# A change to a kernel

A Trainium2 kernel in Tile for eight cores. Each change is traced through the code before it is run; then its result is given, and at the end why.

## The inputs

From the reference program:

~~~python
D_MODEL = 1024
BATCH = 1
SEQ = 512
DEPTH = 1
GRID_W = 64
N_META = 16
NA_HEADS = 8
NA_HEAD_DIM = 64
NA_WIN_ROWS = 8
NA_WIN_COLS = 16
DIFF_HEADS = 4
DIFF_HEAD_DIM = 64
NA_WIDTH = NA_HEADS * NA_HEAD_DIM
DIFF_WIDTH = DIFF_HEADS * 2 * DIFF_HEAD_DIM
N_BRANCH = 2
IN_SPLITS = (NA_WIDTH, NA_WIDTH, NA_WIDTH, DIFF_WIDTH, DIFF_WIDTH, DIFF_WIDTH, D_MODEL, D_MODEL)
IN_COLS = sum(IN_SPLITS)
D_FF = -(-(8 * D_MODEL) // (3 * 256)) * 256
Q_BLOCK = 128
ROPE_THETA = 10000.0
NORM_EPS = 1e-6
SUBLN_EPS = 1e-5
kernel_name = "hybrid_natten_diffattn_gated_block"
_drawn_inputs = setup_float32
def setup_float32(seed: int = 0) -> dict:
    key = jax.random.key(0)
    ks = jax.random.split(key, 20)
    f32 = jnp.float32
    def nrm(k, shape, scale):
        return jax.random.normal(k, shape, f32) * scale
    return {
        "x": nrm(ks[0], (BATCH, SEQ, D_MODEL), 1.0),
        "meta_tokens": nrm(ks[1], (N_META, D_MODEL), 1.0),
        "mix_norm": 1.0 + nrm(ks[2], (DEPTH, D_MODEL), 0.02),
        "w_in": nrm(ks[3], (DEPTH, D_MODEL, IN_COLS), D_MODEL ** -0.5),
        "na_rpb": nrm(ks[4], (DEPTH, NA_HEADS, 2 * NA_WIN_ROWS - 1, 2 * NA_WIN_COLS - 1), 0.1),
        "lambda_q1": nrm(ks[5], (DEPTH, DIFF_HEAD_DIM), 0.1),
        "lambda_k1": nrm(ks[6], (DEPTH, DIFF_HEAD_DIM), 0.1),
        "lambda_q2": nrm(ks[7], (DEPTH, DIFF_HEAD_DIM), 0.1),
        "lambda_k2": nrm(ks[8], (DEPTH, DIFF_HEAD_DIM), 0.1),
        "diff_subln": 1.0 + nrm(ks[9], (DEPTH, 2 * DIFF_HEAD_DIM), 0.02),
        "w_na_out": nrm(ks[10], (DEPTH, NA_WIDTH, D_MODEL), NA_WIDTH ** -0.5),
        "w_diff_out": nrm(ks[11], (DEPTH, DIFF_WIDTH, D_MODEL), DIFF_WIDTH ** -0.5),
        "w_o": nrm(ks[12], (DEPTH, D_MODEL, D_MODEL), D_MODEL ** -0.5),
        "ffn_norm": 1.0 + nrm(ks[13], (DEPTH, D_MODEL), 0.02),
        "w_gate": nrm(ks[14], (DEPTH, D_MODEL, D_FF), D_MODEL ** -0.5),
        "w_up": nrm(ks[15], (DEPTH, D_MODEL, D_FF), D_MODEL ** -0.5),
        "w_down": nrm(ks[16], (DEPTH, D_FF, D_MODEL), D_FF ** -0.5),
        "final_norm": 1.0 + nrm(ks[17], (D_MODEL,), 0.02),
    }
def setup_float32(seed=0):
    import zlib
    import numpy as np
    out = dict(_drawn_inputs(seed))
    spreads = {}
    factors = {'mix_norm': 3.299,
     'na_rpb': 8.0,
     'lambda_q1': 8.0,
     'lambda_k2': 3.286,
     'diff_subln': 5.661,
     'ffn_norm': 3.968,
     'final_norm': 2.868}
    for name, (base, spread) in spreads.items():
        noise = np.random.default_rng([zlib.crc32(name.encode()), seed]).standard_normal(out[name].shape)
        drawn = base * np.exp(spread * noise) if base else spread * noise
        out[name] = __import__('jax').numpy.asarray(drawn.astype(out[name].dtype))
    for name, factor in factors.items():
        out[name] = (out[name] * factor).astype(out[name].dtype)
    return out
def setup_inputs():
    return {k: jnp.asarray(v).astype(jnp.bfloat16) for k, v in setup_float32(0).items()}
~~~

## The kernel

This version passes the check below.

~~~python
import numpy as np
import ml_dtypes
import concourse.bass as bass
from concourse import mybir
BF = mybir.dt.bfloat16
FH = mybir.dt.float16
F32 = mybir.dt.float32
OP = mybir.AluOpType
AF = mybir.ActivationFunctionType
AX = mybir.AxisListType
COMPUTE = {mybir.EngineType.PE, mybir.EngineType.Activation, mybir.EngineType.DVE, mybir.EngineType.Pool, mybir.EngineType.SP}
GROUPS = [list(range(8))]
ALL = ("core_a", "core_b", "hbm")
PARTS = [(0, 16), (16, 32), (48, 16)]
BAND = [0, 1, 3, 4]
ORDER = """
hv1:D pk0:P0 hv2:D hv0:D hv3:D pq0:P1 hv4:D hv5:G prm:P0 pk1:P hv6:D rbv:D hv7:D rlm:D pcol:P1 c16:D pmk:P2 rc:A pq1:P c16m:D uvk:D c16q:D pdk:P0
uvq:D pe0:P3 kD:D pdq:P0 pe1:P qD:A sd01:P1 kN:D sd00:P0 bias2:G vm:P2 md01:D qN:D ed01:A v2:P1 bias0:G md00:D cvm:A sd10:P1 cv2:A lamA:D v3:P0
ed00:A bias1:G md10:D lamE:A v1:P3 cv3:A lamB:D ed10:A vx:G rd00:D rd01:D sd11:P0 np0:D cv1:A v0:P2 rd10:D md11:D np1:A pgs:P1 nd0:D cv0:A pmn:P0
g0a:P3 gall:A ed11:A kNm:D td0:P1 sn2:P2 rd11:D cd0:A nd1:D sn3:P1 mn2:D td1:P0 mn3:D en2:A sn0:P0 cd1:A nn2:D sn1:P2 mn0:D en3:A g0b:P mn1:D en0:A
po:P1 nn3:D en1:A nn0:D tn3:P0 osq:A nn1:D tn2:P2 cn3:A g0c:P cn2:D od:A pss:P0 tn0:P2 rs:D tn1:P1 pow:G cn0:D g0d:P cn1:A g1a:P0 dg2:D gt0:D pon:P2
th0:A prb:P1 maN0:D g1b:P rg0:G maD:D maN1:A g1c:P ra:G g1d:P gt1:D pd0:P3 napG:G napD:D th1:A pd1:P1 m20:D pn0:P2 rg1:G pn1:P0 m10:D mm0:D m11:D
pxa:P1 m21:D mm1:D pxb:P
"""
WARM = "0"
KIND = [0, 1, 1, 2]
def input_shard_spec():
    return {
        "x": (None, ALL, None),
        "na_rpb": (None, ALL, None, None),
        "w_gate": (None, None, ALL),
        "w_up": (None, None, ALL),
        "w_down": (None, ALL, None),
    }
def _consts():
    half = 32
    inv = 10000.0 ** (-np.arange(half, dtype=np.float64) / half)
    grid = 16 + np.arange(512).reshape(8, 8, 8).transpose(1, 0, 2).reshape(512)
    pos = np.concatenate([grid, np.arange(16)])
    ang = pos[None, :] * inv[:, None]
    c = np.concatenate([np.cos(ang)] * 4, 0)
    s = np.concatenate([np.sin(ang), -np.sin(ang)] * 2, 0)
    kk = np.stack([c, s], 1)
    eye = np.eye(128)
    perm = np.zeros((128, 128))
    perm[np.arange(128), np.arange(128) ^ 32] = 1.0
    tabh = np.concatenate([eye, perm], 1).astype(np.float16)
    ropek = kk.reshape(128, 1056).astype(np.float16)
    p = 127 - np.arange(128)
    qq = 8 * (p // 64) + p % 8
    m = np.zeros((128, 2, 3, 32))
    for y, (j, b) in enumerate([(0, 0), (1, 8), (3, 32)]):
        qc = 16 * j + qq
        cs = np.clip(qc - 8, 0, 48)
        kc = b + np.arange(32)
        ok = (kc[None, :] >= cs[:, None]) & (kc[None, :] < cs[:, None] + 16)
        m[:, 0, y] = ok
        m[:, 1, y] = np.where(ok, 0.0, -1e30)
    tabb = np.concatenate([eye, eye[::-1], m.reshape(128, 192), np.kron(np.eye(32), np.ones((4, 4)))], 1).astype(ml_dtypes.bfloat16)
    return tabh, ropek, tabb
def kernel(tc, ins, outs):
    nc = tc.nc
    tabh_np, ropek_np, tabb_np = _consts()
    tabh_d = nc.inline_tensor(tabh_np, name="tabh")
    ropek_d = nc.inline_tensor(ropek_np, name="ropek")
    tabb_d = nc.inline_tensor(tabb_np, name="tabb")
    x = ins["x"][0]
    w_in = ins["w_in"][0].rearrange("(k p) c -> p k c", p=128)
    def kp(ap):
        return ap.rearrange("(k p) c -> p k c", p=128)
    with tc.sbuf_pool(name="main", bufs=1) as P, tc.tile_pool(name="scr", bufs=1, space=bass.MemoryType.DRAM) as D:
        hg = [P.tile([128, 4, 8, 64], FH, name=f"hg{h}") for h in range(2)]
        rb = P.tile([128, 8, 64], FH, name="rb")
        rg = [P.tile([128, 8, 64], FH, name=f"rg{i}") for i in range(2)]
        ra = P.tile([128, 8, 64], FH, name="ra")
        xh = [P.tile([128, 8, 8, T], FH, name=f"xh{p}") for p, (o, T) in enumerate(PARTS)]
        r2 = P.tile([128, 8, 64], FH, name="r2")
        yr = [P.tile([128, 8, 8, T], BF, name=f"yr{p}") for p, (o, T) in enumerate(PARTS)]
        oa = [P.tile([4 * T, 8, 256], BF, name=f"oa{p}") for p, (o, T) in enumerate(PARTS)]
        identt = P.tile([128, 128], BF, name="ident_s")
        tabb = P.tile([128, 448], BF, name="tabb_s")
        xl = P.tile([64, 1024], BF, name="xl")
        xm = P.tile([16, 1024], BF, name="xm")
        gv = P.tile([17, 128], BF, name="gv")
        z = P.tile([16, 64], BF, name="z")
        zd = D.tile([16, 64], BF, name="zd")
        tabh = P.tile([128, 256], FH, name="tabh_s")
        ropek = P.tile([128, 2, 528], FH, name="ropek_s")
        wn = P.tile([128, 8, 128], BF, name="wn")
        wk = P.tile([128, 8, 128], BF, name="wk")
        wq = P.tile([128, 8, 128], BF, name="wq")
        wv = P.tile([128, 8, 192], BF, name="wv")
        wga = P.tile([128, 8, 256], BF, name="wga")
        bz = P.tile([128, 8, 64], BF, name="bz")
        lamv = P.tile([128, 4, 64], BF, name="lamv")
        wna = P.tile([128, 4, 1024], BF, name="wna")
        wdf = P.tile([128, 4, 1024], BF, name="wdf")
        wo = P.tile([128, 8, 1024], BF, name="wo")
        wg = P.tile([128, 8, 352], BF, name="wg")
        wu = P.tile([128, 8, 352], BF, name="wu")
        wd = P.tile([128, 3, 1024], BF, name="wd")
        nc.gpsimd.memset(identt[:], 1.0)
        nc.gpsimd.affine_select(identt[:], identt[:], [[1, 128]], OP.is_equal, 0.0, base=0, channel_multiplier=-1)
        nc.scalar.dma_start(out=xl[:], in_=x)
        nc.scalar.dma_start(out=gv[0:8], in_=ins["mix_norm"][0].rearrange("(k p) -> k p", p=128))
        nc.scalar.dma_start(out=xm[:], in_=ins["meta_tokens"][:, :])
        dum = P.tile([128, 1], F32, name="dum")
        nc.vector.memset(dum[:], 0.0)
        nc.scalar.activation(dum[:], dum[:], AF.Exp)
        pid = nc.sync.partition_id()
        hd = (pid // 2) * 128
        nc.gpsimd.memset(z[:], 0.0)
        nc.gpsimd.dma_start(out=z[0:15, 16:47], in_=ins["na_rpb"][0, 0])
        nc.sync.dma_start(out=wk[:], in_=w_in[:, :, bass.ds(hd + 2048, 128)])
        nc.sync.dma_start(out=wq[:], in_=w_in[:, :, bass.ds(hd + 1536, 128)])
        nc.sync.dma_start(out=zd[:], in_=z[:])
        zap = zd[:]
        grow = P.tile([128, 256], BF, name="grow")
        def late_loads():
            nc.sync.dma_start(out=ropek[:].rearrange("p a t -> p (a t)"), in_=ropek_d[:, :])
            nc.sync.dma_start(out=tabh[:], in_=tabh_d[:, :])
            nc.sync.dma_start(out=wn[:, :, 0:64], in_=w_in[:, :, bass.ds(pid * 64, 64)])
            nc.sync.dma_start(out=wn[:, :, 64:128], in_=w_in[:, :, bass.ds(pid * 64 + 512, 64)])
            nc.sync.dma_start(out=wv[:, :, 64:192], in_=w_in[:, :, bass.ds(hd + 2560, 128)])
            nc.sync.dma_start(out=wv[:, :, 0:64], in_=w_in[:, :, bass.ds(pid * 64 + 1024, 64)])
            nc.sync.dma_start(out=tabb[:], in_=tabb_d[:, 128:576])
            for a in range(2):
                src = bass.AP(tensor=zap.tensor, offset=zap.offset + 8 * a, ap=[[64, 8], [1, 8], [1, 512]])
                nc.sync.dma_start(out=bz[64 * a:64 * a + 64].rearrange("p a b -> p (a b)"), in_=src)
            nc.sync.dma_start(out=wga[:], in_=w_in[:, :, bass.ds(pid * 256 + 3072, 256)])
            for i, n in enumerate(["lambda_q1", "lambda_q2", "lambda_k1", "lambda_k2"]):
                nc.sync.dma_start(out=lamv[:, i, :], in_=ins[n][0:1, :].to_broadcast([128, 64]))
            nc.sync.dma_start(out=gv[16:17], in_=ins["diff_subln"][0:1, :])
            nc.sync.dma_start(out=gv[8:16], in_=ins["ffn_norm"][0].rearrange("(k p) -> k p", p=128))
            nc.sync.dma_start(out=wdf[:], in_=kp(ins["w_diff_out"][0]))
            nc.sync.dma_start(out=wna[:], in_=kp(ins["w_na_out"][0]))
            nc.sync.dma_start(out=wo[:, 0:8:2], in_=kp(ins["w_o"][0])[:, 0:8:2])
            nc.sync.dma_start(out=wo[:, 1:8:2], in_=kp(ins["w_o"][0])[:, 1:8:2])
            nc.sync.dma_start(out=wg[:, 0:4], in_=kp(ins["w_gate"][0])[:, 0:4])
        def loads_after_attention():
            nc.sync.dma_start(out=wg[:, 4:8], in_=kp(ins["w_gate"][0])[:, 4:8])
        def loads_after_gate1():
            nc.sync.dma_start(out=wu[:], in_=kp(ins["w_up"][0]))
        def loads_after_merge():
            nc.sync.dma_start(out=wd[:, 0:2], in_=kp(ins["w_down"][0][0:256]))
            nc.sync.dma_start(out=wd[0:96, 2], in_=ins["w_down"][0][256:352])
            fn = ins["final_norm"][0:1024]
            nc.sync.dma_start(out=grow[:], in_=bass.AP(tensor=fn.tensor, offset=fn.offset, ap=[[0, 32], [256, 4], [1, 256]]))
        identb = identt[:]
        flip = tabb[:, 0:128]
        mask = tabb[:, 128:320].rearrange("p (a y c) -> p a y c", a=2, y=3)
        identh = tabh[:, 0:128]
        permh = tabh[:, 128:256]
        mhalf = P.tile([128, 2], F32, name="mhalf")
        nc.vector.memset(mhalf[:], -0.5)
        onesb = P.tile([128, 512], BF, name="onesb")
        nc.vector.memset(onesb[:], 1.0)
        onesh = P.tile([128, 128], FH, name="onesh")
        nc.vector.memset(onesh[:], 1.0)
        pn = [P.tile([128, 384], FH, name=f"pn{t}") for t in range(4)]
        pa = [P.tile([128, 640], FH, name=f"pa{t}") for t in range(2)]
        vxt = [P.tile([128, 64], FH, name=f"vxt{j}") for j in range(2)]
        vtm = P.tile([128, 192], FH, name="vtm")
        nc.gpsimd.memset(vtm[:], 0.0)
        for t in range(4):
            o = 64 * (BAND[t] % 2)
            if o:
                nc.gpsimd.memset(pn[t][:, 0:o], 0.0)
                nc.gpsimd.memset(vxt[t - 1][:], 0.0)
            nc.gpsimd.memset(pn[t][:, 272 + o:384], 0.0)
        for t in range(2):
            nc.gpsimd.memset(pa[t][:, 528:640], 0.0)
        va = P.tile([128, 4, 192], FH, name="va")
        mg = [P.tile([128, 8, 64], FH, name=f"mg{i}") for i in range(2)]
        ma = P.tile([128, 8, 64], FH, name="ma")
        hl = P.tile([128, 8, 64], FH, name="hl")
        hm = P.tile([128, 8, 16], FH, name="hm")
        qN = P.tile([64, 512], FH, name="qN")
        kN = P.tile([64, 528], FH, name="kN")
        qD = P.tile([128, 256], FH, name="qD")
        kD = P.tile([128, 528], FH, name="kD")
        xT = P.tile([128, 8, 64], BF, name="xT")
        x1 = [P.tile([128, 8, T], BF, name=f"x1{p}") for p, (o, T) in enumerate(PARTS)]
        xg = [P.tile([128, 8, T], FH, name=f"xg{p}") for p, (o, T) in enumerate(PARTS)]
        rall = P.tile([64, 2], F32, name="rall")
        nc.vector.memset(rall[:], 1.0)
        nlam = P.tile([128, 1], F32, name="nlam")
        gall = P.tile([128, 17], F32, name="gall")
        gmix = P.tile([128, 8], FH, name="gmix")
        fold = P.tile([128, 128], F32, name="fold")
        shared = [hg[0], hg[1], rb, ra, rg[0], rg[1], r2] + xh + yr + oa
        with tc.collective(replica_groups=GROUPS, sems=17, shared_outs=[t[:] for t in shared]) as cc:
            def flat(ap):
                n = len(ap.shape)
                return ap if n == 3 else ap.rearrange("p s a f -> p s (a f)")
            def gather(i, dst, src, pat="R p f -> S p R f"):
                inc = cc.remote_dma_broadcast_einops(dst, src, remote_sem=cc.sems[i], repeat=pat)
                cc.wait_inc(cc.sems[i], inc, acquire=[dst])
            def a2a(i, dst, src):
                inc = cc.remote_dma_broadcast_einops(flat(dst), flat(src), remote_sem=cc.sems[i], rearrange="R P S F -> S P R F")
                cc.wait_inc(cc.sems[i], inc, acquire=[dst])
            with tc.manual_schedule(engines=COMPUTE), tc.psum_pool(name="ps1", bufs=4) as PS, tc.sbuf_pool(name="w1", bufs=2) as W:
                warm = PS.tile([128, 512], F32, tag="sd1", name="warm", bufs=1)
                def dummy(n, w=512):
                    for i in range(n):
                        nc.tensor.matmul(warm[:, 0:w], onesb[:, 0:128], onesb[:, 0:w], start=True, stop=True)
                vpar = nc.vector.partition_id() % 2
                dummy(4)
                dummy(2, 128)
                pgm = PS.tile([128, 8], BF, tag="mm0", name="pgm", bufs=1)
                nc.tensor.transpose(pgm[:], gv[0:8, :], identb[0:8, 0:8])
                nc.vector.tensor_copy(gmix[:], pgm[:])
                tp = PS.tile([128, 8, 64], BF, tag="mm1", name="tp", bufs=1)
                for k in range(8):
                    nc.tensor.transpose(tp[:, k, :], xl[:, 128 * k:128 * k + 128], identb[0:64, 0:64])
                dummy(4)
                for h in range(2):
                    sl = slice(4 * h, 4 * h + 4)
                    nc.vector.tensor_tensor(hl[:, sl], tp[:, sl], gmix[:, sl].unsqueeze(2).to_broadcast([128, 4, 64]), OP.mult)
                    gather(h, hg[h][:], hl[:, sl], "R p k f -> S p k R f")
                junk = W.tile([64, 1024], BF, tag="junk", name="junk")
                nc.scalar.activation(junk[:], xl[:], AF.Square, accum_out=rall[:, 0:1])
                dgl = W.tile([64, 80], FH, tag="dg", name="dgl")
                rl = P.tile([128, 80], FH, name="rl")
                prl = PS.tile([128, 64], F32, tag="mm2", name="prl", bufs=1)
                rm = rl[:, 64:80]
                def row_rms(n, i, lo, hi, pr):
                    r = rall[0:n, i:i + 1]
                    nc.vector.tensor_scalar(r, r, 1.0 / 1024, 1e-6, OP.mult, OP.add)
                    nc.gpsimd.tensor_tensor(r, r, mhalf[0:n, 0:1], OP.pow)
                    nc.vector.tensor_scalar(dgl[0:n, lo:hi], identb[0:n, 0:n], r, None, OP.mult)
                    nc.tensor.matmul(pr[:], onesh[0:n, :], dgl[0:n, lo:hi], start=True, stop=True)
                    nc.vector.tensor_copy(rl[:, lo:hi], pr[:])
                row_rms(64, 0, 0, 64, prl)
                gather(2, rb[:], rl[:, 0:64])
                nc.vector.tensor_copy(ropek[0:1, 0, 0:1], rl[0:1, 0:1])
                late_loads()
                dummy(4)
                ppar = nc.tensor.partition_id() % 2
                tpm = PS.tile([128, 8, 16], BF, tag="mm3", name="tpm", bufs=1)
                for k in range(8):
                    nc.tensor.transpose(tpm[:, k, :], xm[:, 128 * k:128 * k + 128], identb[0:16, 0:16])
                nc.vector.tensor_tensor(hm[:], tpm[:], gmix[:].unsqueeze(2).to_broadcast([128, 8, 16]), OP.mult)
                junk2 = W.tile([16, 1024], BF, tag="junk", name="junk2")
                nc.scalar.activation(junk2[:], xm[:], AF.Square, accum_out=rall[0:16, 1:2])
                r = rall[0:16, 1:2]
                nc.vector.tensor_scalar(r, r, 1.0 / 1024, 1e-6, OP.mult, OP.add)
                nc.gpsimd.tensor_tensor(r, r, mhalf[0:16, 0:1], OP.pow)
                nc.vector.tensor_scalar(dgl[0:16, 64:80], identb[0:16, 0:16], r, None, OP.mult)
                nc.scalar.copy(xT[:], tp[:])
                hv = P.tile([128, 8, 512], FH, name="hv")
                rbv = P.tile([128, 512], FH, name="rbv")
                def blocks(ap):
                    return ap.rearrange("p r (b c) -> p b r c", c=8)
                def hs(k):
                    return blocks(hg[k // 4][:, k % 4])
                bt = P.tile([128, 3, 4, 8, 8], BF, name="bt")
                def bias(y, eng):
                    o = [16, 8, 0][y]
                    bv = bt[:, y].rearrange("p b r c -> p r b c")
                    mv = [mask[:, i, y].rearrange("p (b c) -> p b c", b=4).unsqueeze(1).to_broadcast([128, 8, 4, 8]) for i in range(2)]
                    eng.tensor_tensor(bv, bz[:, :, o:o + 32].rearrange("p r (b c) -> p r b c", b=4), mv[0], OP.mult)
                    eng.tensor_tensor(bv, bv, mv[1], OP.add)
                rbf = rbv[:]
                rbq = rbv[:].rearrange("p (g c) -> p g c", c=8)
                e0 = identb[:, 0:1]
                st = {}
                ops = {}
                rc = W.tile([128, 8], F32, tag="rc", name="rc")
                c16 = W.tile([128, 528], FH, tag="c16", name="c16")
                uvk = W.tile([128, 2, 528], FH, tag="uvk", name="uvk")
                c16q = W.tile([128, 256], FH, tag="c16q", name="c16q")
                uvq = W.tile([128, 2, 256], FH, tag="uvq", name="uvq")
                ptn = P.tile([128, 4, 3, 128], FH, name="ptn")
                ptd = P.tile([128, 5, 2, 128], FH, name="ptd")
                osq = W.tile([128, 256], BF, tag="osq", name="osq")
                od = W.tile([128, 256], F32, tag="od", name="od")
                rs = W.tile([128, 2], F32, tag="rs", name="rs")
                dg2 = W.tile([128, 2, 128], FH, tag="dg2", name="dg2")
                lprod = W.tile([128, 2, 64], F32, tag="lp", name="lprod")
                lsum = W.tile([128, 2], F32, tag="ls", name="lsum")
                def b4(ap, c=8):
                    return ap.rearrange("p (b r c) -> p b r c", b=8, c=c)
                def op(f):
                    ops[f.__name__] = f
                    return f
                def copy(e, out, in_, scale=None):
                    if scale is None:
                        (nc.scalar.copy if e == "A" else nc.vector.tensor_copy)(out, in_)
                    elif e == "A":
                        nc.scalar.activation(out, in_, AF.Copy, scale=scale)
                    else:
                        nc.vector.tensor_scalar(out, in_, scale, None, OP.mult)
                def psum(shape, dtype, name, tag="mm"):
                    st[name] = PS.tile(shape, dtype, tag=tag + st.get("slot", "0"), name=name, bufs=1)
                    return st[name]
                def small(name):
                    return W.tile([128, 1], F32, tag=name, name=name, bufs=8)
                for k in range(8):
                    ops[f"hv{k}"] = lambda e, k=k: (nc.gpsimd if e == "G" else nc.vector).tensor_copy(b4(hv[:, k]), hs(k))
                ops["prm"] = lambda e: nc.tensor.matmul(psum([128, 16], F32, "prm", "sd")[:], onesh[0:16, :], dgl[0:16, 64:80], start=True, stop=True)
                ops["rlm"] = lambda e: copy(e, rm, st["prm"][:])
                ops["rbv"] = lambda e: (nc.gpsimd if e == "G" else nc.vector).tensor_copy(b4(rbv[:]), blocks(rb[:]))
                @op
                def lamA(e):
                    nc.vector.tensor_tensor(lprod[:], lamv[:, 0:2, :], lamv[:, 2:4, :], OP.mult)
                    nc.vector.reduce_sum(lsum[:], lprod[:], axis=AX.X)
                ops["lamE"] = lambda e: nc.scalar.activation(lsum[:], lsum[:], AF.Exp)
                @op
                def lamB(e):
                    nc.vector.tensor_tensor(nlam[:], lsum[:, 1:2], lsum[:, 0:1], OP.subtract)
                    nc.vector.tensor_scalar(nlam[:], nlam[:], -0.2, None, OP.add)
                def proj(out, w, lo, hi):
                    for k in range(lo, hi):
                        nc.tensor.matmul(out, w[:, k, :], hs(k), start=k == 0, stop=k == 7)
                def meta(out, w):
                    for k in range(8):
                        nc.tensor.matmul(out, w[:, k, :], hm[:, k, :], start=k == 0, stop=k == 7)
                ops["pe0"] = lambda e: proj(psum([128, 512], F32, "pe")[:], wn, 0, 4)
                ops["pe1"] = lambda e: proj(st["pe"][:], wn, 4, 8)
                ops["pmn"] = lambda e: meta(psum([128, 16], F32, "pmn")[:], wn)
                ops["pk0"] = lambda e: proj(psum([128, 512], F32, "pk")[:], wk, 0, 4)
                ops["pk1"] = lambda e: proj(st["pk"][:], wk, 4, 8)
                ops["pmk"] = lambda e: meta(psum([128, 16], F32, "pmk")[:], wk)
                @op
                def pcol(e):
                    t = psum([128, 8], F32, "pcol", "sd")
                    for i in range(0, 8, 2):
                        nc.tensor.matmul(t[:, i:i + 1], rbv[:, 64 * i:64 * i + 128], e0, start=True, stop=True)
                    nc.tensor.matmul(t[0:16, 7:8], rm, e0, start=True, stop=True)
                @op
                def rc_(e):
                    copy(e, rc[:, 0:7:2], st["pcol"][:, 0:7:2])
                    copy(e, rc[0:16, 7:8], st["pcol"][0:16, 7:8])
                ops["rc"] = rc_
                ops["qN"] = lambda e: nc.vector.scalar_tensor_tensor(qN[:], st["pe"][0:64], 0.125, rbf[0:64], OP.mult, OP.mult)
                ops["kN"] = lambda e: nc.vector.tensor_tensor(kN[:, 0:512], st["pe"][64:128], rbf[64:128], OP.mult)
                ops["kNm"] = lambda e: nc.vector.tensor_tensor(kN[:, 512:528], st["pmn"][64:128], rm[64:128], OP.mult)
                for y in range(3):
                    ops[f"bias{y}"] = lambda e, y=y: bias(y, nc.vector if e == "D" else nc.gpsimd)
                ops["c16"] = lambda e: nc.vector.tensor_tensor(c16[:, 0:512], st["pk"][:], rbf, OP.mult)
                ops["c16m"] = lambda e: nc.vector.tensor_tensor(c16[:, 512:528], st["pmk"][:], rm, OP.mult)
                ops["uvk"] = lambda e: nc.vector.tensor_tensor(uvk[:], ropek[:], c16[:].unsqueeze(1).to_broadcast([128, 2, 528]), OP.mult)
                @op
                def pdk(e):
                    t = psum([128, 1024], F32, "pdk", "sd")
                    for i, m in enumerate((identh, permh)):
                        nc.tensor.matmul(t[:, 0:512], m, uvk[:, i, 0:512], start=i == 0, stop=i == 1)
                    for i, m in enumerate((identh, permh)):
                        nc.tensor.matmul(t[:, 512:528], m, uvk[:, i, 512:528], start=i == 0, stop=i == 1)
                ops["kD"] = lambda e: copy(e, kD[:], st["pdk"][:, 0:528])
                def pq(t, lo, hi):
                    for k in range(lo, hi):
                        nc.tensor.matmul(t[:], wq[:, k, :], hs(k)[:, :, :, bass.ds(ppar * 4, 4)], start=k == 0, stop=k == 7)
                ops["pq0"] = lambda e: pq(psum([128, 256], F32, "pq"), 0, 4)
                ops["pq1"] = lambda e: pq(st["pq"], 4, 8)
                ops["c16q"] = lambda e: nc.vector.scalar_tensor_tensor(c16q[:].rearrange("p (g c) -> p g c", c=4), st["pq"][:].rearrange("p (g c) -> p g c", c=4), 0.125, rbq[:, :, bass.ds(vpar * 4, 4)], OP.mult, OP.mult)
                ops["uvq"] = lambda e: nc.vector.tensor_tensor(uvq[:].rearrange("p a (g c) -> p a g c", c=4), ropek[:, :, 0:512].rearrange("p a (g c) -> p a g c", c=8)[:, :, :, bass.ds(vpar * 4, 4)], c16q[:].rearrange("p (g c) -> p g c", c=4).unsqueeze(1).to_broadcast([128, 2, 64, 4]), OP.mult)
                @op
                def pdq(e):
                    t = psum([128, 256], F32, "pdq")
                    for i, m in enumerate((identh, permh)):
                        nc.tensor.matmul(t[:], m, uvq[:, i, :], start=i == 0, stop=i == 1)
                ops["qD"] = lambda e: copy(e, qD[:], st["pdq"][:])
                def sn(j):
                    s = psum([128, 272], F32, f"sn{j}")
                    lhs = qN[:, 128 * j:128 * j + 128]
                    nc.tensor.matmul(s[:, 0:256], lhs, kN[:, 64 * BAND[j]:64 * BAND[j] + 256], start=True, stop=False)
                    nc.tensor.matmul(s[:, 0:256], flip, bt[:, KIND[j]].rearrange("p b r c -> p (b r c)"), start=False, stop=True)
                    nc.tensor.matmul(s[:, 256:272], lhs, kN[:, 512:528], start=True, stop=True)
                def rowmax(n, w):
                    nm = st["m" + n] = small("nm")
                    nc.vector.tensor_reduce(nm[:], st["s" + n][:, 0:w], AX.X, OP.max, negate=True)
                def pnv(j):
                    o = 64 * (BAND[j] % 2)
                    return pn[j][:, o:o + 272]
                def expo(n, w, p):
                    sm = st["z" + n] = small("sm")
                    nc.scalar.activation(p, st["s" + n][:, 0:w], AF.Exp, bias=st["m" + n][:], accum_out=sm[:])
                def nn(j):
                    sm = st[f"zn{j}"]
                    nc.vector.reciprocal(sm[:], sm[:])
                    nc.vector.tensor_scalar(pnv(j), pnv(j), sm[:], None, OP.mult)
                def tn(j):
                    t = psum([128, 3, 128], FH, f"tn{j}")
                    for kb in range(3):
                        nc.tensor.transpose(t[:, kb, :], pn[j][:, 128 * kb:128 * kb + 128], identh)
                for j in range(4):
                    ops[f"sn{j}"] = lambda e, j=j: sn(j)
                    ops[f"mn{j}"] = lambda e, j=j: rowmax(f"n{j}", 272)
                    ops[f"en{j}"] = lambda e, j=j: expo(f"n{j}", 272, pnv(j))
                    ops[f"nn{j}"] = lambda e, j=j: nn(j)
                    ops[f"tn{j}"] = lambda e, j=j: tn(j)
                    ops[f"cn{j}"] = lambda e, j=j: copy(e, ptn[:, j], st[f"tn{j}"][:])
                def sd(t, c):
                    lo = 64 * c
                    s = psum([128, 1024], F32, f"sd{t}{c}", "sd")
                    qs = qD[lo:lo + 64, 128 * t:128 * t + 128]
                    nc.tensor.matmul(s[:, 0:512], qs, kD[lo:lo + 64, 0:512], start=True, stop=True)
                    nc.tensor.matmul(s[:, 512:528], qs, kD[lo:lo + 64, 512:528], start=True, stop=True)
                def ed(t, c):
                    p = st["p", t, c] = W.tile([128, 528], FH, tag=f"pc{c}", name="pc")
                    expo(f"d{t}{c}", 528, p[:])
                def rd(t, c):
                    s = st[f"zd{t}{c}"]
                    nc.vector.reciprocal(s[:], s[:])
                    if c:
                        nc.vector.tensor_tensor(s[:], s[:], nlam[:], OP.mult)
                def np_(t, e):
                    p0 = st["p", t, 0]
                    copy(e, p0[:], p0[:], st[f"zd{t}0"][:])
                def nd(t):
                    nc.vector.scalar_tensor_tensor(pa[t][:, 0:528], st["p", t, 1][:], st[f"zd{t}1"][:], st["p", t, 0][:], OP.mult, OP.add)
                def td(t):
                    tpp = psum([128, 5, 128], FH, f"td{t}", "sd")
                    for kb in range(5):
                        nc.tensor.transpose(tpp[:, kb, :], pa[t][:, 128 * kb:128 * kb + 128], identh)
                for t in range(2):
                    for c in range(2):
                        ops[f"sd{t}{c}"] = lambda e, t=t, c=c: sd(t, c)
                        ops[f"md{t}{c}"] = lambda e, t=t, c=c: rowmax(f"d{t}{c}", 528)
                        ops[f"ed{t}{c}"] = lambda e, t=t, c=c: ed(t, c)
                        ops[f"rd{t}{c}"] = lambda e, t=t, c=c: rd(t, c)
                    ops[f"np{t}"] = lambda e, t=t: np_(t, nc.vector if e == "D" else nc.gpsimd)
                    ops[f"nd{t}"] = lambda e, t=t: nd(t)
                    ops[f"td{t}"] = lambda e, t=t: td(t)
                    ops[f"cd{t}"] = lambda e, t=t: copy(e, ptd[:, :, t, :], st[f"td{t}"][:])
                def ht(k, i):
                    return hv[:, k, 64 * i:64 * i + 128]
                def v(i):
                    t = psum([128, 192], F32, f"v{i}")
                    for k in range(8):
                        nc.tensor.matmul(t[:], ht(k, 2 * i), wv[:, k, :], start=k == 0, stop=k == 7)
                for i in range(4):
                    ops[f"v{i}"] = lambda e, i=i: v(i)
                    ops[f"cv{i}"] = lambda e, i=i: copy(e, va[:, i, :], st[f"v{i}"][:], rc[:, 2 * i:2 * i + 1])
                @op
                def vm(e):
                    t = psum([16, 192], F32, "vm")
                    for k in range(8):
                        nc.tensor.matmul(t[:], hm[:, k, :], wv[:, k, :], start=k == 0, stop=k == 7)
                ops["cvm"] = lambda e: copy(e, vtm[0:16, :], st["vm"][:], rc[0:16, 7:8])
                @op
                def vx(e):
                    for j in range(2):
                        nc.gpsimd.tensor_copy(vxt[j][0:64, :], va[0:64, 2 + j, 0:64])
                        nc.gpsimd.tensor_copy(vxt[j][64:80, :], vtm[0:16, 0:64])
                ops["pgs"] = lambda e: nc.tensor.transpose(psum([128, 17], BF, "pgs")[:], gv[:], identb[0:17, 0:17])
                ops["gall"] = lambda e: copy(e, gall[:], st["pgs"][:])
                @op
                def po(e):
                    t = psum([128, 256], F32, "po")
                    for kb in range(5):
                        nc.tensor.matmul(t[:], va[:, kb, 64:192] if kb < 4 else vtm[:, 64:192], ptd[:, kb].rearrange("p t q -> p (t q)"), start=kb == 0, stop=kb == 4)
                ops["osq"] = lambda e: nc.scalar.activation(osq[:], st["po"][:], AF.Square)
                ops["od"] = lambda e: copy(e, od[:], st["po"][:], gall[:, 16:17])
                @op
                def pss(e):
                    t = psum([128, 2], F32, "pss")
                    for i in range(2):
                        nc.tensor.matmul(t[:, i:i + 1], osq[:, 128 * i:128 * i + 128], onesb[:, 0:1], start=True, stop=True)
                ops["rs"] = lambda e: nc.vector.tensor_scalar(rs[:], st["pss"][:], 1.0 / 128, 1e-5, OP.mult, OP.add)
                ops["pow"] = lambda e: nc.gpsimd.tensor_tensor(rs[:], rs[:], mhalf[:], OP.pow)
                ops["dg2"] = lambda e: [nc.vector.tensor_scalar(dg2[:, i, :], identh, rs[:, i:i + 1], 0.8, OP.mult, OP.mult) for i in range(2)]
                ops["prb"] = lambda e: nc.tensor.matmul(psum([128, 256], F32, "prb")[:], onesh[:], dg2[:].rearrange("p a b -> p (a b)"), start=True, stop=True)
                ops["maD"] = lambda e: nc.vector.tensor_tensor(ma[:, :, 0:32].rearrange("p s (b c) -> p b s c", c=4), od[:].rearrange("p (b s c) -> p b s c", b=8, c=4),
                                                               st["prb"][:].rearrange("p (b s c) -> p b s c", b=8, c=4), OP.mult)
                @op
                def pon(e):
                    t = psum([64, 8, 64], F32, "pon")
                    for j in range(4):
                        for kb in range(3):
                            odd = BAND[j] % 2
                            lhs = va[:, BAND[j] // 2 + kb, 0:64] if kb < 2 else vxt[j - 1][:] if odd else vtm[:, 0:64]
                            nc.tensor.matmul(t[:, 2 * j:2 * j + 2].rearrange("p s c -> p (s c)"), lhs, ptn[:, j, kb, :], start=kb == 0, stop=kb == 2)
                for u in range(2):
                    ops[f"maN{u}"] = lambda e, u=u: copy(e, ma[64 * u:64 * u + 64, :, 32:64].rearrange("p s (b c) -> p b s c", c=4),
                                                         st["pon"][:].rearrange("p b (s c) -> p b s c", c=8)[:, :, :, 4 * u:4 * u + 4])
                def ra_(e):
                    a2a(3, ra[:], ma[:])
                    nc.gpsimd.tensor_copy(fold[:], tabb[:, 320:448])
                    nc.gpsimd.tensor_copy(wg[0:1, 4, 0:1], ma[0:1, 7, 63:64])
                    loads_after_attention()
                ops["ra"] = ra_
                for i in range(2):
                    for n in range(4):
                        ops[f"g{i}{'abcd'[n]}"] = lambda e, i=i, n=n: proj((psum([128, 512], F32, f"g{i}") if n == 0 else st[f"g{i}"])[:], wga[:, :, 128 * i:128 * i + 128], 2 * n, 2 * n + 2)
                def gt(i):
                    t = st["gt", i] = W.tile([128, 512], F32, tag="gt", name="gt")
                    nc.vector.tensor_tensor(t[:], st[f"g{i}"][:], rbf, OP.mult)
                def th(i):
                    for u in range(2):
                        nc.scalar.activation(mg[i][:, :, 32 * u:32 * u + 32].rearrange("p s (b c) -> p b s c", c=4),
                                             st["gt", i][:].rearrange("p (b s c) -> p b s c", b=8, c=8)[:, :, :, 4 * u:4 * u + 4], AF.Tanh, scale=0.5)
                def rg_(i):
                    a2a(4 + i, rg[i][:], mg[i][:])
                    if i == 1:
                        nc.gpsimd.tensor_copy(wu[0:1, 0, 0:1], mg[1][0:1, 7, 63:64])
                        loads_after_gate1()
                for i in range(2):
                    ops[f"gt{i}"] = lambda e, i=i: gt(i)
                    ops[f"th{i}"] = lambda e, i=i: th(i)
                    ops[f"rg{i}"] = lambda e, i=i: rg_(i)
                nap = P.tile([128, 4, 64], FH, name="nap")
                m2, m1, mm = [[W.tile([128, 4, 64], d, tag=f"{n}{g}", name=f"{n}{g}") for g in range(2)] for n, d in (("mb", F32), ("mc", F32), ("mm", BF))]
                def nap_(u, eng):
                    for e in range(2):
                        eng(nap[64 * e:64 * e + 64, :, 32 * u:32 * u + 32], ra[64 * u:64 * u + 64, e::2, 32:64])
                ops["napD"] = lambda e: nap_(0, nc.vector.tensor_copy)
                ops["napG"] = lambda e: nap_(1, nc.gpsimd.tensor_copy)
                def pdf(g):
                    t = psum([128, 4, 64], F32, f"pd{g}")
                    for d in range(4):
                        for k in range(4):
                            c = 256 * d + 128 * g
                            nc.tensor.matmul(t[:, d, :], wdf[:, k, c:c + 128], ra[:, 2 * k:2 * k + 2, 0:32], start=k == 0, stop=k == 3)
                def pna(g):
                    t = psum([128, 4, 64], F32, f"pn{g}")
                    for d in range(4):
                        for k in range(4):
                            c = 256 * d + 128 * g
                            nc.tensor.matmul(t[:, d, :], wna[:, k, c:c + 128], nap[:, k, :], start=k == 0, stop=k == 3)
                for g in range(2):
                    ops[f"pd{g}"] = lambda e, g=g: pdf(g)
                    ops[f"pn{g}"] = lambda e, g=g: pna(g)
                    ops[f"m2{g}"] = lambda e, g=g: nc.vector.scalar_tensor_tensor(m2[g][:], rg[g][:, 4:8], 1.0, st[f"pd{g}"][:], OP.add, OP.mult)
                    ops[f"m1{g}"] = lambda e, g=g: nc.vector.scalar_tensor_tensor(m1[g][:], rg[g][:, 0:4], 1.0, st[f"pn{g}"][:], OP.add, OP.mult)
                    ops[f"mm{g}"] = lambda e, g=g: nc.vector.tensor_tensor(mm[g][:], m1[g][:], m2[g][:], OP.add)
                def px(kg):
                    t = psum([128, 8, 64], F32, "px", "sd") if kg == 0 else st["px"]
                    for d in range(8):
                        for k in range(4):
                            nc.tensor.matmul(t[:, d, :], wo[:, 2 * k + kg, 128 * d:128 * d + 128], mm[kg][:, k, :].rearrange("p (h b c) -> p b h c", h=2, c=4),
                                             start=kg == 0 and k == 0 and d == 0, stop=kg == 1 and k == 3 and d == 7, skip_group_check=True)
                ops["pxa"] = lambda e: px(0)
                ops["pxb"] = lambda e: px(1)
                for step in ORDER.split():
                    name, e = step.split(":")
                    st["slot"] = e[1:]
                    ops[name](e[0])
                px = st["px"]
                warm = PS.tile([128, 512], F32, tag="sd" + WARM, name="warm2", bufs=1)
                dummy(6)
                xsq = W.tile([128, 8, 64], BF, tag="xsq", name="xsq")
                def x_new(p):
                    o, T = PARTS[p]
                    nc.vector.scalar_tensor_tensor(x1[p][:], px[:, :, o:o + T], 0.5, xT[:, :, o:o + T], OP.mult, OP.add)
                    nc.scalar.activation(xsq[:, :, o:o + T], x1[p][:], AF.Square)
                def x_gain(p):
                    nc.vector.tensor_tensor(xg[p][:], x1[p][:], gall[:, 8:16].unsqueeze(2).to_broadcast([128, 8, PARTS[p][1]]), OP.mult)
                x_new(0)
                x_gain(0)
                gather(6, xh[0][:], xg[0][:], "R p k f -> S p R k f")
                x_new(1)
                x_new(2)
                x_gain(1)
                gather(7, xh[1][:], xg[1][:], "R p k f -> S p R k f")
                pr = PS.tile([64, 1], F32, tag="mm0", name="pr", bufs=1)
                for k in range(8):
                    nc.tensor.matmul(pr[:], xsq[:, k, :], onesb[:, 0:1], start=k == 0, stop=k == 7)
                rx = W.tile([64, 1], F32, tag="rx", name="rx")
                nc.vector.tensor_scalar(rx[:], pr[:], 1.0 / 1024, 1e-6, OP.mult, OP.add)
                nc.gpsimd.tensor_tensor(rx[:], rx[:], mhalf[0:64, 0:1], OP.pow)
                x_gain(2)
                dg3 = P.tile([64, 64], FH, name="dg3")
                nc.vector.tensor_scalar(dg3[:], identh[0:64, 0:64], rx[:], None, OP.mult)
            with tc.psum_pool(name="ps3", bufs=3, reuse_waits="tile") as PS, tc.sbuf_pool(name="w3", bufs=2) as W:
                act, un, red = {}, {}, {}
                def mm(p, f):
                    o, T = PARTS[p]
                    m = 128 if f < 2 else 96
                    if f == 0:
                        act[p] = W.tile([128, 3, 8 * T], BF, tag=f"act{p}", name="act", bufs=1)
                    pgu = PS.tile([128, 2, 8, T], F32, tag="pg", name="pgu")
                    for i, w in enumerate((wg, wu)):
                        for k in range(8):
                            nc.tensor.matmul(pgu[:m, i], w[:, k, 128 * f:128 * f + m], xh[p][:, :, k, :], start=k == 0, stop=k == 7)
                    un[p, f] = pgu
                def e1(p, f, mul=nc.gpsimd):
                    o, T = PARTS[p]
                    m = 128 if f < 2 else 96
                    rv = r2[:, :, o:o + T]
                    gs = W.tile([128, 8, T], F32, tag="gs", name="gs")
                    nc.vector.tensor_tensor(gs[:m], un[p, f][:m, 0], rv[:m], OP.mult)
                    th = W.tile([128, 8, T], F32, tag="th", name="th")
                    nc.scalar.activation(th[:m], gs[:m], AF.Tanh, scale=0.5)
                    us = W.tile([128, 8, T], F32, tag="us", name="us")
                    nc.vector.scalar_tensor_tensor(us[:m], un[p, f][:m, 1], 0.5, rv[:m], OP.mult, OP.mult)
                    gu = W.tile([128, 8, T], F32, tag="gu", name="gu")
                    mul.tensor_tensor(gu[:m], gs[:m], us[:m], OP.mult)
                    un[p, f, 1] = th, gu
                def e2(p, f):
                    m = 128 if f < 2 else 96
                    th, gu = un[p, f, 1]
                    nc.vector.scalar_tensor_tensor(act[p][:m, f, :].rearrange("p (s t) -> p s t", s=8), th[:m], 1.0, gu[:m], OP.add, OP.mult)
                def down(p, hooks={}):
                    o, T = PARTS[p]
                    ym = W.tile([128, 8, 8, T], BF, tag=f"ym{p}", name="ym", bufs=1)
                    pys = {}
                    steps = [(d, f) for f in range(3) for d in range(4)]
                    for d, f in steps:
                        hooks.get((d, f), lambda: None)()
                        if f == 0:
                            pys[d] = PS.tile([128, 2, 8 * T], F32, tag="py" if d < 3 else "pg", name="py")
                        py = pys[d]
                        m = 128 if f < 2 else 96
                        for e in range(2):
                            nc.tensor.matmul(py[:, e], wd[:m, f, 256 * d + 128 * e:256 * d + 128 * e + 128], act[p][:m, f, :],
                                             start=f == 0 and e == 0, stop=f == 2 and e == 1, skip_group_check=True)
                        if f == 2:
                            (nc.vector.tensor_copy if d % 2 == 0 else nc.scalar.copy)(ym[:, :, 2 * d:2 * d + 2, :].rearrange("p s e f -> p e s f"), py[:].rearrange("p e (s f) -> p e s f", s=8))
                    a2a(10 + p, yr[p][:], ym[:])
                def red_s(p):
                    src = yr[p]
                    for n in (4, 2, 1):
                        dst = W.tile([128, n, 8, PARTS[p][1]], F32, tag=f"rs{n}", name="rsum", bufs=1)
                        red[p, n] = lambda a=src, d=dst, n=n: nc.gpsimd.tensor_tensor(d[:], a[:, 0:n], a[:, n:2 * n], OP.add)
                        src = dst
                    red[p] = src
                def red_y(p):
                    o, T = PARTS[p]
                    yb = W.tile([128, 2, T, 4], BF, tag="yb", name="yb")
                    nc.gpsimd.tensor_tensor(yb[:].rearrange("p e t q -> p q e t"), red[p][:, 0].rearrange("p (q e) t -> p q e t", e=2), x1[p][:].rearrange("p (q e) t -> p q e t", e=2), OP.add)
                    red[p] = yb
                def red_a(p, hooks={}):
                    o, T = PARTS[p]
                    pz = PS.tile([128, 8, T], F32, tag="pg", name="pz")
                    for s in range(8):
                        hooks.get(s, lambda: None)()
                        nc.tensor.matmul(pz[:], identb, yr[p][:, s], start=s == 0, stop=s == 7)
                    yb = W.tile([128, 2, T, 4], BF, tag="yb", name="yb")
                    nc.vector.tensor_tensor(yb[:].rearrange("p e t q -> p q e t"), pz[:].rearrange("p (q e) t -> p q e t", e=2), x1[p][:].rearrange("p (q e) t -> p q e t", e=2), OP.add)
                    red[p] = yb
                def red_b(p):
                    o, T = PARTS[p]
                    n, yb = 4 * T, red[p]
                    pf = PS.tile([n, 256], F32, tag="py", name="pf") if p else PS.tile([n, 256], F32, tag="pf", name="pf", bufs=1)
                    for e in range(2):
                        nc.tensor.matmul(pf[:, 128 * e:128 * e + 128], yb[:, e].rearrange("p t q -> p (t q)"), identb, start=True, stop=True)
                    junk = W.tile([n, 256], BF, tag="junk", name="junk3")
                    ss = W.tile([n, 1], F32, tag="ss", name="ss")
                    nc.scalar.activation(junk[:], pf[:, 0:256], AF.Square, accum_out=ss[:])
                    if p == 0:
                        pg = W.tile([n, 256], F32, tag="pg", name="pg4")
                        nc.vector.tensor_tensor(pg[:], pf[:], grow[0:n], OP.mult)
                        pf = pg
                    red[p] = pf, ss
                def red_c(p):
                    o, T = PARTS[p]
                    n = 4 * T
                    pf, ss = red[p]
                    pfs = PS.tile([n, 1], F32, tag="pfs", name="pfs", bufs=1)
                    nc.tensor.matmul(pfs[:], fold[0:n, 0:n], ss[:], start=True, stop=True)
                    ro = W.tile([n, 1], F32, tag="ro", name="ro")
                    nc.vector.tensor_scalar(ro[:], pfs[:], 1.0 / 1024, 1e-6, OP.mult, OP.add)
                    nc.gpsimd.tensor_tensor(ro[:], ro[:], mhalf[0:n, 0:1], OP.pow)
                    red[p] = pf, ro
                def red_d(p):
                    o, T = PARTS[p]
                    n = 4 * T
                    pf, ro = red[p]
                    of = W.tile([n, 256], BF, tag="of", name="of")
                    if p == 0:
                        nc.gpsimd.tensor_tensor(of[:], pf[:], ro[:].to_broadcast([n, 256]), OP.mult)
                    else:
                        nc.vector.scalar_tensor_tensor(of[:], pf[:], ro[:], grow[0:n], OP.mult, OP.mult)
                    if p == 1:
                        gather(14, oa[p][0:64], of[0:64])
                        gather(16, oa[p][64:128], of[64:128])
                    else:
                        gather(13 + p, oa[p][:], of[:])
                def fill(n):
                    t = PS.tile([128, 512], F32, tag="py", name="warm3")
                    for i in range(n):
                        nc.tensor.matmul(t[:], onesb[:, 0:128], onesb[:], start=True, stop=True)
                def store(p, eng=nc.sync, halves=(0, 2)):
                    o, T = PARTS[p]
                    n = 2 * T
                    ov = outs[0][0].rearrange("(r h) (q d) -> (h q) r d", r=8, q=4)
                    lo, hi = n * halves[0], n * halves[1]
                    eng.dma_start(out=ov[4 * o + lo:4 * o + hi], in_=oa[p][lo:hi])
                with tc.manual_schedule(engines=COMPUTE):
                    mm(0, 0)
                    prx = PS.tile([128, 64], F32, tag="pfs", name="prx", bufs=1)
                    nc.tensor.matmul(prx[:], onesh[0:64, :], dg3[:], start=True, stop=True)
                    rxb = P.tile([128, 64], FH, name="rxb")
                    nc.scalar.copy(rxb[:], prx[:])
                    gather(9, r2[:], rxb[:])
                    gather(8, xh[2][:], xg[2][:], "R p k f -> S p R k f")
                    nc.gpsimd.tensor_copy(wd[0:1, 0, 0:1], rxb[0:1, 0:1])
                    loads_after_merge()
                    mm(0, 1)
                    e1(0, 0)
                    mm(0, 2)
                    e1(0, 1)
                    e2(0, 0)
                    mm(1, 0)
                    e1(0, 2)
                    e2(0, 1)
                    e2(0, 2)
                    down(0)
                    e1(1, 0)
                    mm(1, 1)
                    e2(1, 0)
                    e1(1, 1)
                    mm(1, 2)
                    e2(1, 1)
                    e1(1, 2)
                    mm(2, 0)
                    e2(1, 2)
                    red_s(0)
                    red[0, 4]()
                    e1(2, 0)
                    down(1)
                    e2(2, 0)
                    red[0, 2]()
                    red[0, 1]()
                    red_y(0)
                    mm(2, 1)
                    e1(2, 1, nc.vector)
                    mm(2, 2)
                    e2(2, 1)
                    e1(2, 2, nc.vector)
                    e2(2, 2)
                    down(2, {(2, 1): lambda: red_b(0), })
                    red_c(0)
                    red_a(1)
                    red_d(0)
                    red_b(1)
                    red_a(2)
                    red_c(1)
                    red_b(2)
                    store(0)
                    red_d(1)
                    red_c(2)
                    store(1, nc.sync, (0, 1))
                    red_d(2)
                    store(1, nc.sync, (1, 2))
                    store(2)
~~~

## The check

Each version is built for the chip and then run in the instruction-level simulator with its race detector on. The run must end, and the outputs must be finite and agree with the reference within bounds. A version can fail by a data race, a semaphore race, a deadlock, NaN or inf, wrong values, a read of memory that it has not written, or a refusal by the build. The simulator fills memory that was never written with NaN and refuses most reads of bytes that still belong to an earlier tile. Tile gives a tile its slot at its first write; tiles of one tag take their slots in the order in which the code first writes them, while other ready work may be reordered; a deadlock over slots is found when the kernel is built.

## Change 1, to the kernel above

~~~diff
--- before.py
+++ after.py
@@ -610,6 +610,7 @@
                         if f == 2:
                             (nc.vector.tensor_copy if d % 2 == 0 else nc.scalar.copy)(ym[:, :, 2 * d:2 * d + 2, :].rearrange("p s e f -> p e s f"), py[:].rearrange("p e (s f) -> p e s f", s=8))
                     a2a(10 + p, yr[p][:], ym[:])
+                    return ym
                 def red_s(p):
                     src = yr[p]
                     for n in (4, 2, 1):
@@ -640,10 +641,6 @@
                     junk = W.tile([n, 256], BF, tag="junk", name="junk3")
                     ss = W.tile([n, 1], F32, tag="ss", name="ss")
                     nc.scalar.activation(junk[:], pf[:, 0:256], AF.Square, accum_out=ss[:])
-                    if p == 0:
-                        pg = W.tile([n, 256], F32, tag="pg", name="pg4")
-                        nc.vector.tensor_tensor(pg[:], pf[:], grow[0:n], OP.mult)
-                        pf = pg
                     red[p] = pf, ss
                 def red_c(p):
                     o, T = PARTS[p]
@@ -655,6 +652,12 @@
                     nc.vector.tensor_scalar(ro[:], pfs[:], 1.0 / 1024, 1e-6, OP.mult, OP.add)
                     nc.gpsimd.tensor_tensor(ro[:], ro[:], mhalf[0:n, 0:1], OP.pow)
                     red[p] = pf, ro
+                def red_g(p):
+                    n = 4 * PARTS[p][1]
+                    pf, ro = red[p]
+                    pg = W.tile([n, 256], F32, tag="pg", name="pg4")
+                    nc.vector.tensor_tensor(pg[:], pf[:], grow[0:n], OP.mult)
+                    red[p] = pg, ro
                 def red_d(p):
                     o, T = PARTS[p]
                     n = 4 * T
@@ -711,20 +714,24 @@
                     red_s(0)
                     red[0, 4]()
                     e1(2, 0)
-                    down(1)
-                    e2(2, 0)
                     red[0, 2]()
                     red[0, 1]()
                     red_y(0)
+                    down(1)
+                    e2(2, 0)
                     mm(2, 1)
                     e1(2, 1, nc.vector)
+                    red_b(0)
                     mm(2, 2)
                     e2(2, 1)
                     e1(2, 2, nc.vector)
+                    red_c(0)
                     e2(2, 2)
-                    down(2, {(2, 1): lambda: red_b(0), })
-                    red_c(0)
+                    red_g(0)
+                    ym = down(2)
                     red_a(1)
+                    late = W.tile([1, 1], BF, tag="late", name="late")
+                    nc.gpsimd.tensor_copy(late[:], ym[0:1, 7, 7, 0:1])
                     red_d(0)
                     red_b(1)
                     red_a(2)
~~~

### Trace

1. Hunks in order.
 - `down` now ends with `return ym`. It touches the `ym{p}` tile, bufs=1.
 - `red_b` loses its `if p == 0` block, which multiplied `pf` by `grow` into the SBUF tile `pg4`.
 - `red_g` is new and does that multiply later, under SBUF tag "pg", storing `red[p] = pg, ro`.
 - In the schedule, `red[0, 2]()`, `red[0, 1]()` and `red_y(0)` move ahead of `down(1)` and `e2(2, 0)`.
 - `red_b(0)` moves from the hook in `down(2)` to between `e1(2, 1)` and `mm(2, 2)`. `red_c(0)` moves before `e2(2, 2)`. `red_g(0)` follows `e2(2, 2)`.
 - `ym = down(2)` runs without hooks. After `red_a(1)`, a Pool copy puts `ym[0:1, 7, 7, 0:1]` into the new tile `late` [1,1] BF.

2. `return ym`: does the returned tile stay valid for a later read? The tag is `ym2`, bufs=1, and `down(2)` is its only user, so no later tile takes that slot. For p=2, T=16 and the shape is [128,8,8,16]. The index `[0:1, 7, 7, 0:1]` drops two dimensions and gives [1,1], equal to `late`. The writer is the copy with d=3 (indices 6 and 7 of the third dimension), on ACT since 3 % 2 = 1, and it covers all s including 7. The bytes are written under that name before the read, and Tile orders ACT before Pool. The all-to-all only reads `ym`, so both accesses are reads. Closed.

3. Is the Pool copy legal? Source and destination are SBUF, bf16, one partition, one element. `late` is written and never read, as `junk` is, so it leaves no unwritten read. Space grows by two small slots; skipped.

4. The removed block and its waits. The old block made DVE read `pf` and made `red_d(0)` read SBUF. Does any path now hand Pool a PSUM operand? The chain is: `red_b(0)` stores `pf, ss`; `red_c(0)` reads them and stores `pf, ro`; `red_g(0)` reads `pf, ro` and stores `pg, ro`; `red_d(0)` does `nc.gpsimd.tensor_tensor(of[:], pf[:], ro[:]...)`, where the local name `pf` is now the SBUF tile `pg4`. The Trainium skill's PSUM page says GpSimd cannot access PSUM, and it does not do so here. For p=1 and 2 the branch uses `nc.vector.scalar_tensor_tensor` on PSUM with `grow` in SBUF: one PSUM input, unchanged. The four calls stand in the order b, c, g, d. Closed.

5. `red_g`'s multiply: `pf` [64,256] F32 in PSUM, `grow[0:n]` with n=64, output SBUF F32. DVE has one PSUM tensor input, which is legal. `grow` is loaded by `loads_after_merge()`, traced earlier, and Tile makes DVE wait for it. `pf` is read by ACT (`Square`) and later by DVE in the same bank. The skill's PSUM page counts read against read by two engines as a collision, so what keeps them apart? Tile's bank tracker serializes same-bank pairs on different engines. In addition, DVE's `red_c(0)` depends on `pfs`, which depends on `ss`, the accumulator output of that Square. The Square is therefore done before `red_g(0)`.

6. PSUM slots. "pg" 3, "py" 3, "pf" 1 and "pfs" 1 make 8 banks, each tile at most 2 KiB (T=32: 2·8·32·4 = 2048 bytes). Order on "pg" from there on: mm(1,1), mm(1,2), mm(2,0), down(1) d3, mm(2,1), mm(2,2), down(2) d3, pz1, pz2. It is the same as before, because the moved parts use only "pf" and "pfs". Does a longer-held tile block anything? `pf` lives from `red_b(0)` to `red_g(0)` and has no second user under its tag, since p=1 and 2 take "py". "pfs" runs prx, pfs0, pfs1, pfs2. pfs1 needs the DVE `ro` of p=0, which is issued earlier on DVE. Closed.

7. Walk of "pg" for the tight trips. mm(2,1) needs the slot of mm(1,2), whose readers are the DVE ops of e1(1,2), long issued. mm(2,2) needs the slot of mm(2,0), read by e1(2,0) before `down(1)`. down(2) d3 needs the slot of down(1) d3, evacuated by ACT in `down(1)`; that ACT copy precedes the Square of `red_b(0)` and waits only on PE work of `down(1)`. No cycle.

8. The Pool queue in new order: gu(1,2), red4, gu(2,0), red2, red1, red_y(0), then pow(0), late, red_d(0). red4 waits on `yr[0]`, which needs the all-to-all of `down(0)` from every core; each core issues that before this point. Could Pool stalling on `yr[0]` now hold up `down(1)` in a ring? PE in `down(1)` needs `act[1]`, whose e2(1,2) uses gu(1,2), issued on Pool before red4. Even if the remote DMA of sem 11 is triggered from Pool (the issuing engine is not visible here), it merely follows red_y(0), which depends on nothing of sem 11. No core waits for a later-issued transfer of another core at that spot.

9. `red_b(0)` on PE after mm(2,1): it reads `yb` from red_y(0), which needs rs1 and `x1[0]`, both written. The two matmuls each have start=True into disjoint columns of `pf`. The second clears bits but not data, and nothing accumulates, so the values stand. ACT order is tanh(2,1), Square, tanh(2,2). Square needs PE only up to `red_b(0)`; tanh(2,2) needs DVE gs(2,2), which needs mm(2,2). Acyclic.

10. `red_c(0)` before `e2(2, 2)`: PE issues pfs after mm(2,2) and before `down(2)`. It reads `fold`, written in `ra`, and `ss` from ACT. DVE does gs, us and gu of (2,2), then `ro`, then e2(2,2), then `red_g(0)`. `ro`'s pow is on Pool, in place, and neither e2 nor `red_g` reads `ro`, so DVE does not wait on Pool there. e2(2,2) waits on th(2,2) from ACT, whose gs is earlier on DVE. Closed.

11. SBUF rotation with bufs=2: yb is 0, 1, 2, and the third needs `red_b(0)`'s matmuls, now earlier still. ss, ro and junk have their users in the old order of p. The gs, th, us and gu sequences are untouched: th(2,2) reuses th(2,0), read by e2(2,0) before e1(2,1). rs4, rs2 and rs1 are single uses.

12. `late` on Pool waits for ACT's last copy of `down(2)`, which needs PE `down(2)`, which needs e2(2,2). Does any of these wait for a Pool instruction behind `late`? gu(2,1) and gu(2,2) run on `nc.vector`, gu(2,0) is earlier on Pool, and pow(0) precedes `late`. `red_a(1)` uses PE and DVE only, waiting on sem 11. The send of sem 12 stands before `late` in code. No cycle, and semaphore indices remain distinct (10, 11, 12, 13, 14, 15, 16).

13. Values: the arithmetic of p=0 is still pf·grow·ro, in F32 until `of`. No reordering of sums.

14. Weighing: the riskiest new access is the Pool read of `ym`, together with the longer life of `pf`. The first closes by the ACT copy with d=3 that fills index 7, the second by "pf" having one user and by `red_g(0)` placing the SBUF product in `red[0]` before `red_d(0)`. No fault was found; the forecast is a pass.

Verdict before the run: it passes the check (chance of passing: 93 in 100).

### Result

The version passed the check.

## Why change 1 passed

A near version failed with a data race:

~~~text
concourse.bass_interp.WorkerRaceCondition: Worker process crashed during simulation: 2 (exit code 1), 3 (exit code 1), 4 (exit code 1), 5 (exit code 1), 6 (exit code 1), 7 (exit code 1), 8 (exit code 1)
Worker 2 raised bass_rust.RaceCondition: Multi-core race on oa0_112: prior op issued by core 1, current op issued by core 0 (detected on core 1)
WRITE(oa0_112) without proper synchronization with prior op WRITE(oa0_112) which is core 1 Pool instruction #54, but this WRITE is only synchronized with core 1 Pool instructions through #44.
[cut]
~~~

From that version to this one:

~~~diff
--- before.py
+++ after.py
@@ -731,5 +731,6 @@
                     ym = down(2)
                     red_a(1)
-                    nc.gpsimd.tensor_copy(oa[0][0:1, 0, 0:1], ym[0:1, 7, 7, 0:1])
+                    late = W.tile([1, 1], BF, tag="late", name="late")
+                    nc.gpsimd.tensor_copy(late[:], ym[0:1, 7, 7, 0:1])
                     red_d(0)
                     red_b(1)
~~~

The place where the near version broke is the added Pool copy, through its destination. `oa` is in `shared`. `gather(13 + p, oa[p][:], of[:])` with p=0 has every core push into every receiver's `oa[0]`, each sender filling its own `R` slice. The receiver's `cc.wait_inc(..., acquire=[dst])` executes nothing by default and makes that core's own later accesses of `oa[0]` wait for the count; it holds no peer's push.

The near version aimed the copy at `oa[0][0:1, 0, 0:1]`. Its message reports core 1's Pool write #54 to `oa0` against a write issued by core 0, which was synchronized with core 1's Pool only through #44. #54 is that copy: it is the only local compute write to `oa[0]`, and its element has `R` index 0, the slice that core 0's push for semaphore 13 fills. The rule comes from the message: a local write into bytes that peers push into, placed before the acquire of that push, needs an order reaching those peers.

`late = W.tile([1, 1], BF, tag="late", name="late")` keeps this right. The tile is private, absent from `shared`, and no peer writes it. The copy still makes Pool wait for `ym` before `red_d(0)`. Its source is safe too: `down(2)` fills index 7 in the ACT copy for d=3, and the all-to-all only reads `ym`.

In both the passing kernel before the change and this version, `oa[0]` is written only by the pushes and read by `store(0)` after the acquire.

On a chip. No chip run of this version is shown, and a pass in the simulator leaves that open.

The trace in hindsight. The forecast was right. Steps 2 and 12 decided it: `ym` has one user under its tag and is only read after the ACT copy, and nothing that `late` waits for stands behind it on Pool. Steps 4 to 6 close the longer life of `pf`. What is missing is the destination question: step 3 finds the operands legal and `late` never read, but does not ask whether peers push into the written tile, the one point where the near version failed. Step 8 left open whether Pool issues the remote DMA; the run shows no deadlock in the simulator, but does not tell which engine issues it.

To carry over. When a change adds a dummy local write to force an order before a collective send, check that its destination is a private tile and not a shared buffer that peers push into; a local acquire does not order those peers.
